# A change to a kernel

A Trainium2 kernel in raw Bass. Each change is traced through the code before it is run; then its result is given, and at the end why.

## The inputs

From the reference program:

~~~python
D_MODEL = 1024
BATCH = 1
SEQ = 1024
DEPTH = 1
POOL_WINDOWS = (2, 4, 8, 16)
POOL_GROUPS = len(POOL_WINDOWS)
POOL_WIDTH = D_MODEL
POOL_GROUP_DIM = POOL_WIDTH // POOL_GROUPS
SSM_EXPAND = 2
SSM_INNER = SSM_EXPAND * D_MODEL
SSM_HEAD_DIM = 64
SSM_HEADS = SSM_INNER // SSM_HEAD_DIM
SSM_GROUPS = 8
SSM_HEADS_PER_GROUP = SSM_HEADS // SSM_GROUPS
SSM_STATE = 128
SSM_CONV = 4
SSM_CHUNK = 128
SSM_CONV_DIM = SSM_INNER + 2 * SSM_GROUPS * SSM_STATE
SSM_NORM_GROUP = SSM_INNER // SSM_GROUPS
N_BRANCHES = 2
SPLITS = (
    POOL_WIDTH,
    POOL_WIDTH + SSM_INNER,
    POOL_WIDTH + SSM_INNER + SSM_CONV_DIM,
    POOL_WIDTH + SSM_INNER + SSM_CONV_DIM + SSM_HEADS,
    POOL_WIDTH + SSM_INNER + SSM_CONV_DIM + SSM_HEADS + D_MODEL,
)
IN_COLS = POOL_WIDTH + SSM_INNER + SSM_CONV_DIM + SSM_HEADS + N_BRANCHES * D_MODEL
PEER_HEADS = 8
PEER_KEYS = 128
PEER_EXPERTS = PEER_KEYS * PEER_KEYS
PEER_QUERY = 256
PEER_HALF = PEER_QUERY // 2
PEER_TOPK = 16
def setup_inputs(seed: int = 0) -> dict:
    key = jax.random.key(seed)
    ks = jax.random.split(key, 20)
    f32 = jnp.float32
    nrm = lambda k, shape, scale: jax.random.normal(k, shape, f32) * scale
    dt0 = jnp.exp(jax.random.uniform(ks[6], (DEPTH, SSM_HEADS), f32)
                  * (math.log(0.1) - math.log(0.001)) + math.log(0.001))
    return {
        "x": nrm(ks[0], (BATCH, SEQ, D_MODEL), 1.0),
        "w_in": nrm(ks[1], (DEPTH, D_MODEL, IN_COLS), D_MODEL ** -0.5),
        "pool_w": nrm(ks[2], (DEPTH, POOL_GROUPS, POOL_GROUP_DIM, POOL_GROUP_DIM), POOL_GROUP_DIM ** -0.5),
        "pool_scale": 1.0 + nrm(ks[3], (DEPTH, POOL_WIDTH), 0.02),
        "conv_w": nrm(ks[4], (DEPTH, SSM_CONV, SSM_CONV_DIM), SSM_CONV ** -0.5),
        "conv_b": nrm(ks[5], (DEPTH, SSM_CONV_DIM), 0.02),
        "dt_bias": dt0 + jnp.log(-jnp.expm1(-dt0)),
        "a_log": jnp.log(jax.random.uniform(ks[7], (DEPTH, SSM_HEADS), f32, 1.0, 16.0)),
        "d_skip": 1.0 + nrm(ks[8], (DEPTH, SSM_HEADS), 0.02),
        "ssm_norm_w": 1.0 + nrm(ks[9], (DEPTH, SSM_INNER), 0.02),
        "ssm_out": nrm(ks[10], (DEPTH, SSM_INNER, D_MODEL), SSM_INNER ** -0.5),
        "w_out": nrm(ks[11], (DEPTH, D_MODEL, D_MODEL), D_MODEL ** -0.5 * DN_BETA),
        "ln1_g": 1.0 + nrm(ks[12], (DEPTH, D_MODEL), 0.02),
        "ln1_b": nrm(ks[13], (DEPTH, D_MODEL), 0.02),
        "w_q": nrm(ks[14], (DEPTH, D_MODEL, PEER_HEADS * PEER_QUERY), D_MODEL ** -0.5),
        "sub_keys": nrm(ks[15], (DEPTH, 2, PEER_KEYS, PEER_HALF), PEER_HALF ** -0.5),
        "expert_u": nrm(ks[16], (DEPTH, PEER_EXPERTS, D_MODEL), D_MODEL ** -0.5),
        "expert_v": nrm(ks[17], (DEPTH, PEER_EXPERTS, D_MODEL), DN_BETA),
        "ln2_g": 1.0 + nrm(ks[18], (DEPTH, D_MODEL), 0.02),
        "ln2_b": nrm(ks[19], (DEPTH, D_MODEL), 0.02),
    }
def setup_inputs(seed=0):
    import zlib
    import numpy as np
    out = dict(_drawn_inputs(seed))
    spreads = {}
    factors = {'pool_scale': 3.237, 'd_skip': 3.517, 'ssm_norm_w': 2.791, 'ln2_g': 2.907, 'ln2_b': 2.842}
    for name, (base, spread) in spreads.items():
        noise = np.random.default_rng([zlib.crc32(name.encode()), seed]).standard_normal(out[name].shape)
        drawn = base * np.exp(spread * noise) if base else spread * noise
        out[name] = __import__('jax').numpy.asarray(drawn.astype(out[name].dtype))
    for name, factor in factors.items():
        out[name] = (out[name] * factor).astype(out[name].dtype)
    return out
~~~

## The kernel

This version passes the check below. Parts that the changes do not touch are left out, as marked.

~~~python
from contextlib import ExitStack
import concourse.bass as bass
from concourse import mybir
ALU = mybir.AluOpType
ACT = mybir.ActivationFunctionType
AX = mybir.AxisListType
F32 = mybir.dt.float32
I32 = mybir.dt.int32
U32 = mybir.dt.uint32
BF16 = mybir.dt.bfloat16
ds = bass.ds
P = 128
SEQ = 1024
D = 1024
KD = D // P
T = 256
NT = T // P
CHUNK = (1, 1, 2, 2, 2)
NC = len(CHUNK)
TILES = SEQ // P
FIRST = [sum(CHUNK[:c]) for c in range(NC + 1)]
WINDOWS = (2, 4, 8, 16)
HALO = 16
INNER = 2 * D
HEADS = 32
HD = 64
GROUPS = 8
HG = HEADS // GROUPS
GW = HG * HD
TAPS = 4
PH = 8
KEYS = 128
TOPK = 16
UNITS = NT * PH
CANDIDATES = ((1, 0, 0, 8), (1, 1, 0, 4), (0, 0, 2, 6), (0, 1, 2, 2),
              (1, 0, 8, 8), (1, 1, 4, 4), (0, 0, 8, 8), (0, 1, 4, 4), (1, 2, 2, 3), (0, 2, 3, 2), (1, 3, 3, 1))
FIRST_CAND = sum(n for _, _, _, n in CANDIDATES[:4])
NCAND = sum(n for _, _, _, n in CANDIDATES)
EXPERTS = KEYS * KEYS
ALPHA = 2.0 ** 0.25
EPS = 1e-5
NEG = -1e30
LOWEST = -3.4028234663852886e38
RING = 4
AJ = 4
BA, BC, BW, BD = 8 * AJ, 12, 4, 8
BLOCKS = BA + BC + BW + BD
MA, MC, MW, MD = 12, 8, 4, 8
TA, TW, TD = 12, 4, 8
ROWS = 12
DIAGS = 8
HALF = P // 2
LEAD = 28
PAIRED = 800
GROUP = 4
LEAD2 = 7
WIDE = 10
AHEAD = 5
TILE = PH * TOPK
PAIRS = TILES * TILE
WIDTHS = ((128, 28, 16, 42, 24), (40, 6, 6, 12, 12), (88, 16, 10, 34, 32), (124, 26, 16, 40, 38), (128, 28, 16, 42, 42))
EARLY = 24
BEGIN = [EARLY + sum(map(sum, WIDTHS[1:c])) - (0 if c else sum(WIDTHS[0])) for c in range(NC)]
END = EARLY + sum(map(sum, WIDTHS[1:]))
PA, PC, PW, PD = 32, 7, 16, 42
ATC = AJ * PA
ATW = ATC + 4 * PC
ATD = ATW + PW
EDGES = (0, ATC, ATW, ATD, ATD + PD, ATD + 2 * PD)
def step(c, off):
    stage = max(n for n in range(5) if EDGES[n] <= max(off, 0))
    length = EDGES[stage + 1] - EDGES[stage]
    return BEGIN[c] + sum(WIDTHS[c][:stage]) + (off - EDGES[stage]) * WIDTHS[c][stage] // length
def position(p):
    c = max(c for c in range(NC) if BEGIN[c] <= p)
    at = p - BEGIN[c]
    for stage, width in enumerate(WIDTHS[c]):
        if at < width:
            return c, EDGES[stage] + at * (EDGES[stage + 1] - EDGES[stage]) // width
        at -= width
def step_of_v(q):
    if q >= PAIRED:
        return q + LEAD2
    return min(q + LEAD, PAIRED)
DECAYS = (7, 8, 10, 11)
CONV = (0, 1, 3, 4)
FILL = 3
def made_main(c, m):
    if CHUNK[c] == NT:
        return True
    if m < AJ * MA:
        return m % MA not in DECAYS[2:]
    return not AJ * MA + MC + 2 <= m < AJ * MA + MC + 4
def made_turn(c, m):
    if m < AJ * TA:
        return not (c < FILL and m % TA in CONV or CHUNK[c] < NT and m % TA in (6, 9))
    return CHUNK[c] == NT or not AJ * TA + 2 <= m < AJ * TA + 4
def ordinals(made, n):
    table, total = [], 0
    for c in range(NC):
        table.append([])
        for m in range(n):
            table[c].append(total)
            total += made(c, m)
    return table + [[total]]
MAIN_AT = ordinals(made_main, AJ * MA + MC + MW + MD)
TURN_AT = ordinals(made_turn, AJ * TA + TW + TD)
def where(q):
    tile = q // TILE
    c = max(c for c in range(NC) if FIRST[c] <= tile)
    return c, tile - FIRST[c], q // TOPK - FIRST[c] * PH
def share_of_pe(p):
    if p >= END:
        return 0.6
    c, off = position(p)
    if off < ATC:
        return SHARES[c][0] if off % PA >= 19 else 0.0
    if off < ATW:
        return 0.0
    if off < ATD:
        return SHARES[c][1]
    return SHARES[c][2] if off < ATD + 30 else SHARES[c][3]
SHARES = ((0.0, 0.0, 0.0, 0.0), (0.3, 0.7, 1.0, 1.0), (0.3, 0.7, 1.0, 1.0), (0.8, 0.8, 1.0, 1.0), (0.8, 0.8, 1.0, 1.0))
# ... lines 124 to 149 left out
SETTLE = 6
# ... lines 151 to 163 left out
BANKED = spans_of_bank()
ON_PE, ORDER, BOTH = assign_rows()
PLACE = {(table, q): n for n, (table, q, _, _) in enumerate(ORDER)}
SCAN_ROWS, ZY_ROWS = 3, 2
GUESTS = SCAN_ROWS + ZY_ROWS
ENTER, LEAVE = 8, 4
def step_of(n):
    table, q, _, _ = ORDER[n]
    return step_of_v(q) if table else q
def guest_span(c, g):
    begin = step(c, ATW if g < SCAN_ROWS else ATD) + ENTER
    return max(begin, 0), BEGIN[c + 1] - LEAVE if c + 1 < NC else PAIRED + 1
def assign_buffers():
    used, place_of, before, entry = {}, [], [], {}
# ... lines 178 to 193 left out
BUFFER_OF, BEFORE, ENTRY, USED = assign_buffers()
def guests_done(c, by_pe, first, last):
    spans = [range(*guest_span(c, g)) for g in range(GUESTS)]
    return max([ORDER[n][3] for g in range(first, last) for n in USED[ROWS + g]
                if step_of(n) in spans[g] and ORDER[n][2] == by_pe], default=0)
PE_ORDER = [q for q in range(PAIRS) if ON_PE[q]]
PE_NUMBER = {q: n for n, q in enumerate(PE_ORDER)}
def build(nc, x, xt, wblocks, wdt, poolw, pscale, convw, convb, dtb, alog, dskip, normw,
          ln1g, ln1b, ln2g, ln2b, subkt, eu, ev, euv, out):
    with ExitStack() as ctx:
        def sb(name, shape, dt=F32):
            return ctx.enter_context(nc.sbuf_tensor(name, shape, dt))
        def pb(name):
            return ctx.enter_context(nc.psum_tensor(name, [P, 512], F32))
        def sem(name):
            return ctx.enter_context(nc.semaphore(name))
        main = pb("main0"), pb("main1")
        turn = pb("turn0"), pb("turn1")
        hbank = ctx.enter_context(nc.psum_tensor("hbank", [P, D], F32))
        ybank, stbank = hbank[:, 0:512], hbank[:, 512:1024]
# ... lines 214 to 228 left out
        ident, upper, ones = sb("ident", [P, P]), sb("upper", [P, P]), sb("ones", [P, P])
# ... lines 230 to 245 left out
        BT, CT = sb("BT", [P, 2, T]), sb("CT", [P, 2, T])
# ... lines 247 to 252 left out
        merged = sb("merged", [P, KD, T])
        state = sb("state", [P, INNER])
        lexp = sb("lexp", [P, 2, HG, P])
        gps, asb = (lexp[:, b, :, :].rearrange("p h l -> p (h l)").rearrange("p (a t) -> p a t", a=2) for b in range(2))
        pooled = asb
        mm = sb("mm", [P, 2, HG, P])
        praw = mm[:, :, :, :].rearrange("p b h l -> p (b h l)")[:, 0:2 * (HALO + T)].rearrange("p (a t) -> p a t", a=2)
        scr = sb("scr", [P, 4 * (HALO + T)])
        psa, psb = (scr[:, a * 2 * (HALO + T):(a + 1) * 2 * (HALO + T)].rearrange("p (a t) -> p a t", a=2) for a in range(2))
        xd, xdd = (scr[:, a * 2 * GW:(a + 1) * 2 * GW].rearrange("p (b n) -> p b n", b=2) for a in range(2))
        yt1, yt2 = sb("yt1", [P, GW]), sb("yt2", [P, GW])
        NTH = NT * HEADS
        dtv, dte, dtu, dtl = (yt2[:, a * NTH:(a + 1) * NTH] for a in range(4))
        dt_ = sb("dt_", [P, NTH])
        adt = sb("adt", [P, NTH])
        adtc = sb("adtc", [P, NT, 2 * HG])
        nacum, eacum, dst, cdec = (sb(n, [P, NTH]) for n in ("nacum", "eacum", "dst", "cdec"))
        rms = sb("rms", [P, 4])
        rmsr = sb("rmsr", [P, 4])
        late = sb("late", [P, INNER // P * T])
        yT = late[:, :].rearrange("p (k t) -> p k t", k=INNER // P)
        qT = late[:, 0:1024].rearrange("p (b s t) -> p b s t", b=2, s=2)
        ssb = late[:, 1024:2048].rearrange("p (b r n) -> p b r n", b=2, r=4)
        picked = late[:, 2048:2048 + TOPK * NCAND]
        snext = late[:, 3608:3608 + 2 * KEYS].rearrange("p (s n) -> p s n", s=2)
# ... lines 278 to 306 left out
        BOTHS = len(both)
# ... lines 308 to 321 left out
        main_free = sem("main_free")
        w_made = sem("w_made")
        turn_ready = sem("turn_ready")
        turn_free = sem("turn_free")
        conv_raw = sem("conv_raw")
        conv_first, conv_sum, conv_out = sem("conv_first"), sem("conv_sum"), sem("conv_out")
        pool_raw, pool_done = sem("pool_raw"), sem("pool_done")
        dt_proj, dt_abs, dt_exp, dt_u, dt_ln = (sem(n) for n in ("dt_proj", "dt_abs", "dt_exp", "dt_u", "dt_ln"))
        adt_ready, acum_ready, dec_in, dec_ready = (sem(n) for n in ("adt_ready", "acum_ready", "dec_in", "dec_ready"))
        adtc_ready = sem("adtc_ready")
        l_ready = sem("l_ready")
        m_done = sem("m_done")
        h_banked = sem("h_banked")
        y_ready, y_free, st_ready, st_used = sem("y_ready"), sem("y_free"), sem("st_ready"), sem("st_used")
        ddiag_ready, gated = sem("ddiag_ready"), sem("gated")
        rms_sqrt, rms_rstd = sem("rms_sqrt"), sem("rms_rstd")
        yn_ready = sem("yn_ready")
        pair_merged = sem("pair_merged")
        ln1_var, ln1_std, h_ready = sem("ln1_var"), sem("ln1_std"), sem("h_ready")
# ... lines 341 to 350 left out
        BANKS = 2
        TURNED = 10
        STATE = 1
        NCONST = 10
        def spread(ap, n):
            s = list(ap.shape)
            return ap.unsqueeze(len(s)).to_broadcast(s + [n])
        def heads(table, t, j, gg):
            return table[:, ds(t * HEADS + j * 2 * HG + gg * HG, HG)]
        def weave(slots, front, per_slot=1, after=0, rest=True):
            for n, _ in enumerate(slots):
                if n >= after:
                    for _ in range(per_slot):
                        next(front, None)
            if rest:
                for _ in front:
                    pass
        def mains(c, m):
            return MAIN_AT[c + m // len(MAIN_AT[0])][m % len(MAIN_AT[0])]
        def turns(c, m):
            return TURN_AT[c + m // len(TURN_AT[0])][m % len(TURN_AT[0])]
        def scans(c, j, s):
            return 2 * AJ * FIRST[c] + 2 * CHUNK[c] * j + s
        def emptied(eng, c, m):
            eng.wait_ge(main_free, mains(c, m) + BANKS)
        def unturned(eng, c, m):
            eng.wait_ge(turn_free, turns(c, m) + BANKS)
        def conv_tile(n):
            return (xs[:, 0:2, :], xs[:, 2:4, :], BT, CT)[n]
        def place(c, x):
            return lambda off: step(c, x + off)
        def row(table, q):
            if q >= PAIRED:
                n = q - PAIRED
                return both[n % BOTHS][:, table * D:(table + 1) * D], both_ready[n % BOTHS], (n // BOTHS + 1) * 16
            r, turns_ = BUFFER_OF[PLACE[table, q]]
            return rows[r], row_ready[r], (turns_ + 1) * 16
        def number(table, q):
            if q >= PAIRED:
                return BOTH[q - PAIRED][2]
            return ORDER[PLACE[table, q]][3]
        def groups_before(q):
            return q // TOPK if q < PAIRED else PAIRED // TOPK + (q - PAIRED) // GROUP
        def rows_of_pe(q):
            return sum(ON_PE[:q])
        block = ctx.enter_context(nc.Block())
        @block.sync
        def _(sp):
            def load_blocks(c, b):
                for r in range(RING):
                    sp.wait_ge(block_done, c * BLOCKS + b + r + 1)
                    sp.dma_start(ring[r][:, :, :], wblocks[ds(b + r, 1), :, :].rearrange("o p (k n) -> (o p) k n", k=KD)
                                 ).then_inc(w_ready[r], 16)
                    if c == 0 and b == 0 and r == 1:
                        load_constants()
            def load_constants():
                for dst_, src in ((wdt_s[:, :, :], wdt), (dtb_s[:, :], dtb.to_broadcast([P, HEADS])),
                                  (a_s[:, :], alog.to_broadcast([P, HEADS])), (cw[:, :, :], convw),
                                  (cbias[:, :], convb), (psc[:, :], pscale), (nw[:, :], normw),
                                  (dsk[:, :], dskip), (subk[:, :, :], subkt),
                                  (lng2[:, :], ln2g.to_broadcast([P, D]))):
                    sp.dma_start(dst_, src).then_inc(const_dma, 16)
            def load_xt(c):
                sp.dma_start(xT[:, :, 0:CHUNK[c] * P], xt[:, :, ds(FIRST[c] * P, CHUNK[c] * P)]).then_inc(xt_ready, 16)
            def superchunk(c):
                for j in range(AJ):
# ... lines 417 to 426 left out
                sp.wait_ge(turn_ready, turns(c, AJ * TA) + TURNED)
                sp.dma_start(xres[:, 0:CHUNK[c], :], x[ds(FIRST[c] * P, CHUNK[c] * P), :].rearrange("(t p) d -> p t d", p=P)).then_inc(xres_ready, 16)
                sp.dma_start(lng1, ln1g.to_broadcast([P, D])).then_inc(xres_ready, 16)
                sp.dma_start(lnb1, ln1b.to_broadcast([P, D])).then_inc(xres_ready, 16)
                for m in range(2):
                    load_blocks(c, BA + 8 + m * 4)
                sp.wait_ge(block_done, c * BLOCKS + BA + BC + RING)
            def rest(c):
                for m in range(2):
                    load_blocks(c, BA + 16 + m * 4)
# ... lines 437 to 444 left out
        def _(pool):
            pool.memset(ones[:, :], 1.0).then_inc(const_made, 1)
            pool.memset(mask[:, :], 0.0).then_inc(const_made, 1)
            pool.wait_ge(const_dma, 16 * NCONST)
            pool.memset(ident[:, :], 0.0).then_inc(const_made, 1)
            pool.wait_ge(const_made, 3)
            pool.affine_select(out=ident[:, :], in_=ident[:, :], compare_op=ALU.not_equal, fill=1.0, base=0,
# ... lines 452 to 456 left out
            pool.iota(iota[:, :], pattern=[[EXPERTS, NCAND]], base=0, channel_multiplier=0,
                      allow_small_or_imprecise_dtypes=True).then_inc(const_made, 1)
            for w in range(4):
                pool.iota(pfix[:, w, :], pattern=[[1, 16]], base=1, channel_multiplier=0,
                          allow_small_or_imprecise_dtypes=True).then_inc(const_made, 1)
            for n, (table, q, _, _) in enumerate(ORDER):
                (c, _, u), k = where(q), q % TOPK
# ... lines 464 to 478 left out
            for n, (q, _, _) in enumerate(BOTH):
                (c, _, u), k = where(q), q % TOPK
                r = n % BOTHS
                if n == 0:
                    pool.wait_ge(block_done, NC * BLOCKS + RING)
                    pool.wait_ge(idx_ready, NC * 2)
                if n == RING + 4:
                    pool.wait_ge(row_free, guests_done(NC - 1, False, SCAN_ROWS, GUESTS))
                    pool.wait_ge(row_free_pe, guests_done(NC - 1, True, SCAN_ROWS, GUESTS))
                if n == WIDE:
                    pool.wait_ge(row_free, sum(not by_pe for _, _, by_pe, _ in ORDER))
# ... lines 490 to 497 left out
        def _(pe):
            def block_in(c, turns, n):
                pe.wait_ge(w_ready[n % RING], (c * (BLOCKS // RING) + turns + n // RING + 1) * 16)
                return ring[n % RING]
            def bank(c, m, n):
                pe.wait_ge(main_free, mains(c, m + n) + 1)
                return main[mains(c, m + n) % BANKS]
            def turn_bank(c, m, n):
                pe.wait_ge(turn_free, turns(c, m + n) + 1)
                return turn[turns(c, m + n) % BANKS]
            def channels(c, dst_, w, src):
                tc = CHUNK[c] * P
                for ct in range(2):
                    for k in range(KD):
                        last = pe.matmul(dst_[:, ct * tc:(ct + 1) * tc], w[:, k, ct * P:(ct + 1) * P], src[:, k, 0:tc],
                                         start=(k == 0), stop=(k == KD - 1))
                return last
            def tokens(c, dst_, w, src):
                for t in range(CHUNK[c]):
                    for k in range(KD):
                        last = pe.matmul(dst_[:, t * 256:(t + 1) * 256], src[:, k, t * P:(t + 1) * P], w[:, k, :],
                                         start=(k == 0), stop=(k == KD - 1))
                return last
            def dt_product(c):
                pe.wait_ge(xt_ready, (c + 1) * 16)
                pe.wait_ge(st_used, scans(c, 0, 0) + STATE)
                for t in range(CHUNK[c]):
                    for k in range(KD):
                        last = pe.matmul(stbank[:, 256 + t * HEADS:256 + (t + 1) * HEADS], xT[:, k, t * P:(t + 1) * P],
                                         wdt_s[:, k, :], start=(k == 0), stop=(k == KD - 1))
                last.then_inc(dt_proj, 1)
            def dt_sums(c):
                pe.wait_ge(adt_ready, c + 1)
                nth = CHUNK[c] * HEADS
                pe.matmul(stbank[:, 320:320 + nth], upper[:, :], adt[:, 0:nth], start=True, stop=True)
                pe.matmul(stbank[:, 384:384 + nth], ones[:, :], adt[:, 0:nth], start=True, stop=True).then_inc(acum_ready, 1)
            def scan_scores(c, j, s):
                t, gg = s // 2, s % 2
                lbank = bank(c, j * MA, DECAYS[s])
                pe.matmul(lbank[:, :], ident_short[:, :], mask4, start=True, stop=False,
                          skip_group_check=True)
                for h in range(HG):
                    last = pe.matmul(lbank[:, h * P:(h + 1) * P],
                                     adtc[:, t, gg * HG + h:gg * HG + h + 1].to_broadcast([P, P]), upper[:, :],
                                     start=False, stop=(h == HG - 1), skip_group_check=True)
                last.then_inc(l_ready, 1)
            def scan_outputs(c, j, s):
                t, gg = s // 2, s % 2
                n = scans(c, j, s)
                pe.wait_ge(m_done, n + 3)
                pe.wait_ge(y_free, n + 1)
                if s >= 2:
                    pe.wait_ge(st_used, n - 1 + STATE)
                if s == 0:
                    pe.wait_ge(ddiag_ready, c * AJ + j + 1)
                pe.matmul(ybank[:, GW:2 * GW], CT[:, gg, t * P:(t + 1) * P],
                          state[:, ds(j * 2 * GW + gg * GW, GW)], start=True, stop=False, skip_group_check=True)
                for ct in range(2):
                    pe.matmul(ybank[:, ct * P:(ct + 1) * P], xs[:, 2 * gg + ct, t * P:(t + 1) * P],
                              ddiag[:, 2 * gg + ct, :], start=False, stop=False, skip_group_check=True)
                for h in range(HG):
                    last = pe.matmul(ybank[:, h * HD:(h + 1) * HD], mm[:, s % 2, h, :],
                                     xd[:, s % 2, h * HD:(h + 1) * HD], start=False, stop=(h == HG - 1),
                                     skip_group_check=True)
                last.then_inc(y_ready, 1)
                pe.wait_ge(st_used, n + STATE)
                pe.matmul(stbank[:, 0:GW], btok[:, t, gg * P:(gg + 1) * P], xdd[:, s % 2, :],
                          start=True, stop=True).then_inc(st_ready, 1)
            def convolve(c, j, n):
                pe.wait_ge(conv_raw, (c - FILL) * 4 * AJ + j * 4 + n + 1)
                dst_ = turn_bank(c, j * TA, CONV[n])
                tc = CHUNK[c] * P
                for ct in range(2):
                    for k in range(TAPS):
                        last = pe.matmul(dst_[:, ct * tc:(ct + 1) * tc], cdiag[:, ct, k, :], craw[:, n % 2, ct, k:k + tc],
                                         start=(k == 0), stop=(k == TAPS - 1))
                last.then_inc(turn_ready, 1)
# ... lines 575 to 591 left out
            def until(p):
                nonlocal at
                while at < PAIRS and step_of_v(at) < p:
                    if ON_PE[at]:
                        sum_row(at)
                    at += 1
# ... lines 598 to 616 left out
            def front_a2(c, j):
# ... lines 618 to 634 left out
                for t in range(nt):
                    for ct in range(2):
                        last = pe.transpose(dst_[:, t * 256 + ct * P:t * 256 + (ct + 1) * P],
                                            BT[:, ct, t * P:(t + 1) * P], ident[:, :])
                last.then_inc(turn_ready, 1)
                for t in range(nt):
                    dst_ = turn_bank(c, j * TA, 8 + t)
                    for gg in range(2):
                        last = pe.matmul(dst_[:, gg * P:(gg + 1) * P], BT[:, gg, t * P:(t + 1) * P],
                                         CT[:, gg, t * P:(t + 1) * P], start=True, stop=True)
                    last.then_inc(turn_ready, 1)
                pe.wait_ge(adtc_ready, c * AJ + j + 1)
                unturned(pe, c, j * TA + 8)
                scan_scores(c, j, 0)
                for s in range(2 * nt):
                    if s < 2 * nt - 1:
                        scan_scores(c, j, s + 1)
                    until(o((22, 25, 28, 30)[s]))
                    if c and j == 0 and s == 0:
                        pe.wait_ge(row_free, number(0, BEGIN[c] - 1))
                    scan_outputs(c, j, s)
# ... lines 656 to 658 left out
            def front_a3(c, j):
                until(step(c, (j + 1) * PA + 3))
                pe.wait_ge(yn_ready, c * AJ + j + 1)
                for gg in range(2):
                    dst_ = turn_bank(c, j * TA, 10 + gg)
                    for ct in range(2):
                        for t in range(CHUNK[c]):
                            last = pe.transpose(dst_[:, (ct * CHUNK[c] + t) * P:(ct * CHUNK[c] + t + 1) * P],
                                                yg[:, t, gg * GW + ct * P:gg * GW + (ct + 1) * P], ident[:, :])
                    last.then_inc(turn_ready, 1)
# ... lines 669 to 716 left out
                def query(i, hh):
                    w = block_in(c, (BA + BC + BW) // RING + i, hh)
                    dst_ = bank(c, AJ * MA + MC + MW + i * 4, hh)
                    channels(c, dst_, w, hT).then_inc(block_done, 1)
                def score(i, hh):
                    emptied(pe, c, AJ * MA + MC + MW + i * 4 + hh + 1)
                    dst_ = turn_bank(c, AJ * TA + TW + i * 4, hh)
                    for t in range(CHUNK[c]):
                        for side in range(2):
                            n = t * 2 + side
                            last = pe.matmul(dst_[:, n * KEYS:(n + 1) * KEYS], qT[:, hh % 2, side, t * P:(t + 1) * P],
                                             subk[:, side, :], start=True, stop=True)
                    last.then_inc(turn_ready, 1)
# ... lines 730 to 794 left out
        def _(act):
            def filled(c, blocks, m):
                act.wait_ge(block_done, c * BLOCKS + blocks + RING)
                return main[mains(c, m) % BANKS]
            def turned(c, m, n):
                act.wait_ge(turn_ready, turns(c, m + n) + 1 + TURNED)
                return turn[turns(c, m + n) % BANKS]
# ... lines 802 to 816 left out
            def conv_weights(c, j, n):
                if c < FILL:
                    return
                for ct in range(2):
                    for k in range(TAPS):
                        last = act.activation(cdiag[:, ct, k, :], ident[:, :], ACT.Copy,
                                              scale=cw[:, ds(j * 8 + n * 2 + ct, 1), k:k + 1].rearrange("p a b -> p (a b)"))
                last.then_inc(conv_raw, 1)
            def raw_conv(c, j, n):
# ... lines 826 to 837 left out
                if c < FILL:
                    last.then_inc(conv_first, 1)
            def front_dt(c, part):
                nth = CHUNK[c] * HEADS
                if part == 0:
                    act.wait_ge(dt_abs, c + 1)
                    act.activation(dte[:, 0:nth], dte[:, 0:nth], ACT.Exp).then_inc(dt_exp, 1)
                elif part == 1:
                    act.wait_ge(dt_u, c + 1)
                    act.activation(dtl[:, 0:nth], dtu[:, 0:nth], ACT.Ln).then_inc(dt_ln, 1)
                else:
                    act.wait_ge(dec_in, c + 1)
                    act.activation(dst[:, 0:nth], dst[:, 0:nth], ACT.Exp)
                    act.activation(eacum[:, 0:nth], stbank[:, 320:320 + nth], ACT.Exp)
                    act.activation(cdec[:, 0:nth], stbank[:, 384:384 + nth], ACT.Exp).then_inc(dec_ready, 1)
            at = 0
            def bank_h(n):
                c, first, p, _ = BANKED[n]
                of, t, _ = where(p)
                act.wait_ge(h_ready, p // TILE + 1)
                if first:
                    act.wait_ge(y_free, 2 * AJ * (FIRST[c] + CHUNK[c]) + 1)
                    act.wait_ge(st_used, 2 * AJ * (FIRST[c] + CHUNK[c]) + STATE)
                    act.drain()
                else:
                    act.wait_ge(row_free, number(0, BANKED[n - 1][3] - 1))
                for half in range(2):
                    last = act.copy(hbank[:, half * 512:(half + 1) * 512], hb[of % 2][:, t, half * 512:(half + 1) * 512])
                last.then_inc(h_banked, 1)
            def gelu(q, n):
                b, k = q // TOPK % 2, q % TOPK
                if q >= PAIRED:
                    act.wait_ge(dot_done, q + n - PAIRED)
                else:
                    act.wait_ge(row_free, number(0, q + n - 1))
                act.activation(hgel[:, b, k:k + n], hdot[:, b, k:k + n], ACT.Gelu).then_inc(gelu_ready, 1)
            def diagonal(q):
                n, g = PE_NUMBER[q], q // TOPK
                act.wait_ge(hact_ready, groups_before(q) + 1)
                if n >= DIAGS:
                    act.wait_ge(row_free_pe, n - DIAGS + 1)
                act.activation(vdiag[:, n % DIAGS, :], spots[:, :], ACT.Copy,
                               scale=hact[:, g % 2, q % TOPK:q % TOPK + 1]).then_inc(vdiag_ready, 1)
            def tile_std(t):
                act.wait_ge(ln2_var, t + 1)
                act.activation(pstd[:, :], pstd[:, :], ACT.Sqrt).then_inc(ln2_std, 1)
            def tile_out(t):
                act.wait_ge(out_ready, t + 1)
                act.dma_start(out[ds(t * P, P), :], acc[t % 2][:, :]).then_inc(out_done, 16)
            def until(p):
                nonlocal at
# ... lines 889 to 914 left out
            def front_a1(c, j):
# ... lines 916 to 920 left out
                if c and j == 0:
                    act.wait_ge(row_free, guests_done(c - 1, False, 0, GUESTS))
                    if guests_done(c - 1, True, 0, GUESTS):
                        act.wait_ge(row_free_pe, guests_done(c - 1, True, 0, GUESTS))
                act.copy(praw[:, :, HALO:HALO + tc], src).then_inc(main_free, 1)
                act.copy(praw[:, :, 0:HALO], tail)
# ... lines 927 to 929 left out
                src = filled(c, j * 8 + 2, j * MA + 1)[:, 0:2 * tc].rearrange("p (a t) -> p a t", a=2)
                act.activation(gps[:, :, 0:tc], src, ACT.Sigmoid).then_inc(main_free, 1)
                if j:
                    until(o(5))
# ... lines 934 to 946 left out
            def silu_z(c, j, g):
                nt = CHUNK[c]
                src = filled(c, j * 8 + 7 + g, j * MA + 6 + 3 * g)[:, 0:nt * GW].rearrange("p (t n) -> p t n", t=nt)
                act.activation(zs[:, 0:nt, g * GW:(g + 1) * GW], src, ACT.Silu).then_inc(main_free, 1)
            def front_a2(c, j):
                o = place(c, j * PA)
# ... lines 953 to 972 left out
                for t in range(nt):
                    act.copy(xtok[:, t, :], turned(c, j * TA, 5 + t)[:, :]).then_inc(turn_free, 1)
                act.copy(btok[:, 0:nt, :], turned(c, j * TA, 7)[:, 0:nt * 256].rearrange("p (t n) -> p t n", t=nt)
                         ).then_inc(turn_free, 1)
                until(o(20))
                for t in range(nt):
                    act.copy(cbs[:, 2 * t:2 * t + 2, :],
                             turned(c, j * TA, 8 + t)[:, 0:2 * P].rearrange("p (g l) -> p g l", g=2)).then_inc(turn_free, 1)
            def decays(c, j, s):
                n = scans(c, j, s)
                act.wait_ge(l_ready, n + 1)
                act.wait_ge(m_done, n + 1)
                t, gg = s // 2, s % 2
                lbank = main[mains(c, j * MA + DECAYS[s]) % BANKS]
                for h in range(HG):
                    last = act.activation(lexp[:, s % 2, h, :], lbank[:, h * P:(h + 1) * P], ACT.Exp,
                                          bias=nacum[:, ds(t * HEADS + j * 2 * HG + gg * HG + h, 1)])
                last.then_inc(main_free, 1)
            def front_a3(c, j):
                o = place(c, j * PA)
                steps = 2 * CHUNK[c]
                for s in range(steps):
# ... lines 995 to 999 left out
                for s in range(steps):
                    act.wait_ge(gated, scans(c, j, s) + 1)
                    act.activation(yT[:, j * 4 + s, 0:GW], yg[:, s // 2, (s % 2) * GW:(s % 2 + 1) * GW], ACT.Square,
                                   accum_out=rms[:, s:s + 1])
# ... lines 1004 to 1011 left out
            def turned_y(c, j):
                tc = CHUNK[c] * P
                for gg in range(2):
                    src = turned(c, j * TA, 10 + gg)
                    for ct in range(2):
                        k = j * 4 + gg * 2 + ct
                        last = act.activation(yT[:, ds(k, 1), 0:tc], src[:, ct * tc:(ct + 1) * tc].unsqueeze(1), ACT.Copy,
                                              scale=nw[:, ds(k, 1)])
                    last.then_inc(turn_free, 1)
# ... lines 1021 to 1051 left out
            def front_d(c):
                def query(i, hh):
                    tc = CHUNK[c] * P
                    src = filled(c, BA + BC + BW + i * 4 + hh + 1, AJ * MA + MC + MW + i * 4 + hh
                                 )[:, 0:2 * tc].rearrange("p (a t) -> p a t", a=2)
                    act.copy(qT[:, hh % 2, :, 0:tc], src).then_inc(main_free, 1)
                def score(i, hh):
                    n = 2 * CHUNK[c]
                    src = turned(c, AJ * TA + TW + i * 4, hh)[:, 0:n * KEYS].rearrange("p (a n) -> p a n", a=n)
                    act.wait_ge(topk_done, c * PH + i * 4 + hh + 1)
                    act.copy(ssb[:, hh % 2, 0:n, :], src).then_inc(turn_free, 1)
                def exps(i):
                    act.wait_ge(sm_in, c * 2 + i + 1)
                    all_ = bex[:, 0:4 * CHUNK[c], :]
                    act.activation(all_, all_, ACT.Exp).then_inc(sm_exp, 1)
# ... lines 1067 to 1110 left out
                exps(1)
            act.dma_start(lnb2[:, :], ln2b.to_broadcast([P, D])).then_inc(out_done, 16)
            act.sem_inc(main_free, BANKS)
            act.sem_inc(turn_free, BANKS)
# ... lines 1115 to 1129 left out
        def _(dve):
            def front_dt(c):
# ... lines 1132 to 1143 left out
                dve.wait_ge(dt_exp, c + 1)
                dve.tensor_scalar(u, e, 1.0, None, ALU.add).then_inc(dt_u, 1)
                dve.drain()
                dve.tensor_scalar(dt, u, -1.0, None, ALU.add)
# ... lines 1148 to 1156 left out
                dve.drain()
                dve.scalar_tensor_tensor(out=dt, in0=v, scalar=0.0, in1=l, op0=ALU.max, op1=ALU.add)
                dve.drain()
                dve.tensor_tensor(ad.rearrange("p (t h) -> p t h", t=nt), dt.rearrange("p (t h) -> p t h", t=nt),
                                  a_s[:, :].unsqueeze(1).to_broadcast([P, nt, HEADS]), ALU.mult).then_inc(adt_ready, 1)
                yield
                dve.wait_ge(acum_ready, c + 1)
                dve.tensor_scalar(na, stbank[:, 320:320 + nth], -1.0, None, ALU.mult)
                dve.drain()
                dve.tensor_tensor(de, stbank[:, 384:384 + nth], na, ALU.add).then_inc(dec_in, 1)
                yield
                dve.wait_ge(dec_ready, c + 1)
                dve.tensor_tensor(de, de, dt, ALU.mult)
                dve.drain()
            def pooling(c, j, first):
                dve.wait_ge(pool_raw, c * AJ + j + 1)
                if c and j == 0 and guests_done(c - 1, True, 0, GUESTS):
                    dve.wait_ge(row_free_pe, guests_done(c - 1, True, 0, GUESTS))
                tc = CHUNK[c] * P
                E = HALO + tc
                src, dst_, reach = praw, psa, 1
# ... lines 1178 to 1198 left out
            def convolution(c, j, n):
# ... lines 1200 to 1202 left out
                for k in range(TAPS - 1):
                    for ct in range(2):
                        w = cw[:, ds(j * 8 + n * 2 + ct, 1), k:k + 1].rearrange("p a b -> p (a b)")
                        last = dve.scalar_tensor_tensor(out=dst_[:, ct, :], in0=craw[:, n % 2, ct, k:k + tc], scalar=w,
                                                        in1=dst_[:, ct, :], op0=ALU.mult, op1=ALU.add)
                    if k < TAPS - 2:
                        dve.drain()
                last.then_inc(conv_sum, 1)
                yield
            def merge_pool(c, j):
                unturned(dve, c, j * TA + 3)
                tc = CHUNK[c] * P
                dve.tensor_tensor(merged[:, ds(j * 2, 2), 0:tc], asb[:, :, 0:tc], gps[:, :, 0:tc], ALU.mult)
                for t in range(CHUNK[c]):
                    last = dve.tensor_copy(adtc[:, t, :], adt[:, ds(t * HEADS + j * 2 * HG, 2 * HG)])
                last.then_inc(adtc_ready, 1)
                yield
            def scan_pre(c, j, s):
                t, gg = s // 2, s % 2
                n = scans(c, j, s)
                xv = xtok[:, t, gg * GW:(gg + 1) * GW].rearrange("p (h d) -> p h d", h=HG)
                dve.tensor_tensor(xd[:, s % 2, :].rearrange("p (h d) -> p h d", h=HG), xv,
                                  spread(heads(dt_, t, j, gg), HD), ALU.mult)
                dve.tensor_tensor(xdd[:, s % 2, :].rearrange("p (h d) -> p h d", h=HG), xv,
                                  spread(heads(dst, t, j, gg), HD), ALU.mult)
                yield
                emptied(dve, c, j * MA + DECAYS[s] + 1)
                dve.tensor_tensor(mm[:, s % 2, :, :], lexp[:, s % 2, :, :],
                                  cbs[:, s, :].unsqueeze(1).to_broadcast([P, HG, P]), ALU.mult).then_inc(m_done, 1)
                yield
            def scan_post(c, j, s):
# ... lines 1234 to 1243 left out
                dve.drain()
                dve.tensor_tensor(yt1[:, :], yt1[:, :], ybank[:, 0:GW], ALU.add).then_inc(y_free, 1)
                dve.wait_ge(st_ready, n + 1)
                dve.tensor_tensor(st, st, stbank[:, 0:GW], ALU.add).then_inc(st_used, 1)
                yield
                dve.drain()
                y = yg[:, t, gg * GW:(gg + 1) * GW]
                if s == 1:
                    emptied(dve, c, j * MA + 10)
                dve.tensor_tensor(y, yt1[:, :], zs[:, t, gg * GW:(gg + 1) * GW], ALU.mult).then_inc(gated, 1)
                yield
            def rms_scale(c, j):
                steps = 2 * CHUNK[c]
                yield
                dve.wait_ge(rms_sqrt, c * AJ + j + 1)
                dve.reciprocal(rmsr[:, 0:steps], rms[:, 0:steps]).then_inc(rms_rstd, 1)
                yield
            def scan(c, j):
                unturned(dve, c, j * TA + 8)
                yield from scan_pre(c, j, 0)
                steps = 2 * CHUNK[c]
                for s in range(steps):
                    if s < steps - 1:
                        yield from scan_pre(c, j, s + 1)
                    yield from scan_post(c, j, s)
                yield from rms_scale(c, j)
            def front_pair(c, q):
                tc = CHUNK[c] * P
                g, m = (a[:, q % 2, :, :].rearrange("p a b -> p (a b)")[:, 0:2 * tc].rearrange("p (a t) -> p a t", a=2)
                        for a in (lexp, mm))
                dst_ = merged[:, 2 * q:2 * q + 2, 0:tc]
                emptied(dve, c, AJ * MA + 2 * q + 2)
                dve.tensor_tensor(m, m, g, ALU.mult)
                dve.drain()
                dve.tensor_tensor(dst_, dst_, m, ALU.add).then_inc(pair_merged, 1)
                yield
            def front_w(c):
                for t in range(CHUNK[c]):
# ... lines 1282 to 1292 left out
                    dve.drain()
                    dve.tensor_scalar(lstd[:, t:t + 1], mv[:, t, 1:2], EPS, None, ALU.add).then_inc(ln1_var, 1)
                    yield
                    dve.wait_ge(ln1_std, FIRST[c] + t + 1)
# ... lines 1297 to 1328 left out
            def candidates(c):
# ... lines 1330 to 1363 left out
                dve.tensor_tensor(bex[:, 0:n_u, :], bm[:, 0:n_u, :], bm[:, 0:n_u, 0:1].to_broadcast([P, n_u, TOPK]),
                                  ALU.subtract).then_inc(sm_in, 1)
                dve.drain()
                yield
            def pick(u, units, k, n):
                shape = [P, units, 8, n]
                apart = picked[:, 0:units * 8 * n]
                at_ = posf[:, u:u + units, k:k + 8].unsqueeze(3).to_broadcast(shape)
                expert = candi[:, u:u + units, 0:n].unsqueeze(2).to_broadcast(shape)
                dve.tensor_tensor(apart.bitcast(I32).rearrange("p (u k n) -> p u k n", u=units, k=8), expert, at_, ALU.subtract)
                dve.drain()
                dve.tensor_reduce(self_[:, u:u + units, k:k + 8],
                                  apart.bitcast(U32).rearrange("p (u k n) -> p u k n", u=units, k=8), AX.X, ALU.min)
                dve.drain()
# ... lines 1378 to 1400 left out
            def front_d(c, i):
                for hh in range(4):
                    yield from side_topk(c, i, hh)
                yield from candidates(c)
                yield from choose(c, i)
# ... lines 1406 to 1418 left out
            def weights(q, n):
                g, k = divmod(q, TOPK)
                b = g % 2
                c, _, u = where(q)
                dve.wait_ge(gelu_ready, groups_before(q) + 1)
                dve.tensor_tensor(hact[:, b:b + 1, k:k + n], hgel[:, b:b + 1, k:k + n],
                                  gate[c % 2][:, ds(u, 1), k:k + n], ALU.mult).then_inc(hact_ready, 1)
            summed = weighed = 0
            def sum_row(q):
# ... lines 1428 to 1437 left out
                dve.scalar_tensor_tensor(out=a, in0=r, scalar=hact[:, g % 2, k:k + 1],
                                         in1=a, op0=ALU.mult, op1=ALU.add).then_inc(row_free, 1)
                summed = number(1, q)
            def start_tile(t):
                c, at, _ = where(t * TILE)
                h = hb[c % 2][:, at, :]
                dve.wait_ge(out_done, max(t, 1) * 16)
                dve.tensor_scalar(acc[t % 2][:, :], h, ALPHA, None, ALU.mult)
                dve.drain()
            def finish_tile(t):
# ... lines 1448 to 1461 left out
                dve.drain()
                dve.tensor_scalar(pstd[:, :], pmv[:, 1:2], EPS, None, ALU.add).then_inc(ln2_var, 1)
                yield
                yield
# ... lines 1466 to 1500 left out
            def until(p):
                nonlocal at
                for o in range(at, p):
                    pair(o)
                at = max(at, p)
            def weave(p, front, steps):
                nonlocal at
                start, done = at, 0
                for o in range(start, p):
                    pair(o)
                    while done * (p - start) < (o + 1 - start) * steps:
                        next(front, None)
                        done += 1
                at = max(at, p)
                for _ in front:
                    pass
# ... lines 1517 to 1519 left out
            dve.sem_inc(topk_done, 2)
            dve.memset(eps[:, :], EPS)
            dve.memset(ctail[:, :, :], 0.0)
            dve.memset(ptail[:, :, :], 0.0)
            dve.memset(state[:, :], 0.0)
            dve.drain()
            dve.wait_ge(const_made, 11)
            dve.tensor_copy(ident_short[:, :], ident[:, :])
            dve.tensor_tensor(spots[:, :], ident[:, 0:HALF], ident[:, HALF:P], ALU.add)
            dve.tensor_copy(mask_short[:, :], mask[:, :])
            for w in range(4):
                dve.tensor_scalar(pfix[:, w, :], pfix[:, w, :], float(WINDOWS[w]), None, ALU.min)
            dve.drain()
            dve.reciprocal(pfix[:, :, :], pfix[:, :, :])
            dve.drain()
            for w in range(4):
                dve.tensor_scalar(pfix[:, w, :], pfix[:, w, :], float(WINDOWS[w]), None, ALU.mult)
            dve.wait_ge(const_dma, 16 * NCONST)
            dve.wait_ge(a_made, 1)
# ... lines 1539 to 1576 left out
_OUT = (1, SEQ, D)
def kernel(**inputs):
# ... lines 1579 to 1585 left out
    def blk(w, col):
        return w[:, col:col + 256].reshape(KD, P, 256).transpose(1, 0, 2).reshape(P, KD * 256)
# ... lines 1588 to 1597 left out
    def by_block(v):
        v = v.reshape(-1, 4096)
        cols = []
        for j in range(AJ):
            for c0 in (512 * j, 512 * j + 256, INNER + 256 * j, INNER + D + 256 * j):
                cols += [v[:, c0:c0 + P], v[:, c0 + P:c0 + 2 * P]]
        return np.stack(cols, 0).transpose(2, 0, 1)
# ... lines 1605 to 1624 left out
    args = [nc.dram_tensor(k, v.shape, mybir.dt.from_np(v.dtype), kind="ExternalInput").ap() for k, v in arrays.items()]
    args.append(nc.dram_tensor("h_out", (SEQ, D), F32, kind="ExternalOutput").ap())
# ... lines 1627 to 1630 left out
~~~

## The check

Each version is built for the chip and then run in the instruction-level simulator with its race detector on. The run must end, and the outputs must be finite and agree with the reference within bounds. A version can fail by a data race, a semaphore race, a deadlock, NaN or inf, wrong values, a read of memory that it has not written, or a refusal by the build. The simulator fills memory that was never written with NaN and refuses most reads of bytes that still belong to an earlier tile.

## Change 1, to the kernel above

~~~diff
--- before.py
+++ after.py
@@ -262,10 +262,11 @@
         xd, xdd = (scr[:, a * 2 * GW:(a + 1) * 2 * GW].rearrange("p (b n) -> p b n", b=2) for a in range(2))
         yt1, yt2 = sb("yt1", [P, GW]), sb("yt2", [P, GW])
         NTH = NT * HEADS
+        CUT = 3 * HEADS
         dtv, dte, dtu, dtl = (yt2[:, a * NTH:(a + 1) * NTH] for a in range(4))
         dt_ = sb("dt_", [P, NTH])
         adt = sb("adt", [P, NTH])
-        adtc = sb("adtc", [P, NT, 2 * HG])
+        cuts, which = sb("cuts", [P, NT, P], BF16), sb("which", [P, HEADS], BF16)
         nacum, eacum, dst, cdec = (sb(n, [P, NTH]) for n in ("nacum", "eacum", "dst", "cdec"))
         rms = sb("rms", [P, 4])
         rmsr = sb("rmsr", [P, 4])
@@ -328,7 +329,7 @@
         pool_raw, pool_done = sem("pool_raw"), sem("pool_done")
         dt_proj, dt_abs, dt_exp, dt_u, dt_ln = (sem(n) for n in ("dt_proj", "dt_abs", "dt_exp", "dt_u", "dt_ln"))
         adt_ready, acum_ready, dec_in, dec_ready = (sem(n) for n in ("adt_ready", "acum_ready", "dec_in", "dec_ready"))
-        adtc_ready = sem("adtc_ready")
+        cuts_ready, pool_merged = sem("cuts_ready"), sem("pool_merged")
         l_ready = sem("l_ready")
         m_done = sem("m_done")
         h_banked = sem("h_banked")
@@ -530,16 +531,22 @@
                 pe.wait_ge(adt_ready, c + 1)
                 nth = CHUNK[c] * HEADS
                 pe.matmul(stbank[:, 320:320 + nth], upper[:, :], adt[:, 0:nth], start=True, stop=True)
-                pe.matmul(stbank[:, 384:384 + nth], ones[:, :], adt[:, 0:nth], start=True, stop=True).then_inc(acum_ready, 1)
+                pe.matmul(stbank[:, 384:384 + nth], ones[:, :], adt[:, 0:nth], start=True, stop=True)
+                pe.wait_ge(y_free, scans(c, 0, 0) + 1)
+                for t in range(CHUNK[c]):
+                    for part in range(3):
+                        last = pe.matmul(ybank[part * HEADS:(part + 1) * HEADS, t * P:(t + 1) * P],
+                                         adt[:, t * HEADS:(t + 1) * HEADS], upper[:, :], start=True, stop=True)
+                last.then_inc(acum_ready, 1)
             def scan_scores(c, j, s):
                 t, gg = s // 2, s % 2
                 lbank = bank(c, j * MA, DECAYS[s])
                 pe.matmul(lbank[:, :], ident_short[:, :], mask4, start=True, stop=False,
                           skip_group_check=True)
                 for h in range(HG):
-                    last = pe.matmul(lbank[:, h * P:(h + 1) * P],
-                                     adtc[:, t, gg * HG + h:gg * HG + h + 1].to_broadcast([P, P]), upper[:, :],
-                                     start=False, stop=(h == HG - 1), skip_group_check=True)
+                    head = j * 2 * HG + gg * HG + h
+                    last = pe.matmul(lbank[:, h * P:(h + 1) * P], which[0:CUT, head:head + 1].to_broadcast([CUT, P]),
+                                     cuts[0:CUT, t, :], start=False, stop=(h == HG - 1), skip_group_check=True)
                 last.then_inc(l_ready, 1)
             def scan_outputs(c, j, s):
                 t, gg = s // 2, s % 2
@@ -643,7 +650,7 @@
                         last = pe.matmul(dst_[:, gg * P:(gg + 1) * P], BT[:, gg, t * P:(t + 1) * P],
                                          CT[:, gg, t * P:(t + 1) * P], start=True, stop=True)
                     last.then_inc(turn_ready, 1)
-                pe.wait_ge(adtc_ready, c * AJ + j + 1)
+                pe.wait_ge(cuts_ready, c + 1)
                 unturned(pe, c, j * TA + 8)
                 scan_scores(c, j, 0)
                 for s in range(2 * nt):
@@ -858,6 +865,8 @@
                 if first:
                     act.wait_ge(y_free, 2 * AJ * (FIRST[c] + CHUNK[c]) + 1)
                     act.wait_ge(st_used, 2 * AJ * (FIRST[c] + CHUNK[c]) + STATE)
+                    if c + 1 < NC:
+                        act.wait_ge(cuts_ready, c + 2)
                     act.drain()
                 else:
                     act.wait_ge(row_free, number(0, BANKED[n - 1][3] - 1))
@@ -982,6 +991,8 @@
                 n = scans(c, j, s)
                 act.wait_ge(l_ready, n + 1)
                 act.wait_ge(m_done, n + 1)
+                if s == 0:
+                    act.wait_ge(pool_merged, c * AJ + j + 1)
                 t, gg = s // 2, s % 2
                 lbank = main[mains(c, j * MA + DECAYS[s]) % BANKS]
                 for h in range(HG):
@@ -1165,6 +1176,19 @@
                 dve.drain()
                 dve.tensor_tensor(de, stbank[:, 384:384 + nth], na, ALU.add).then_inc(dec_in, 1)
                 yield
+                sums, rest = ybank[:, 0:nt * P], yt1[:, 0:nt * P]
+                cut = cuts[:, 0:nt, :].rearrange("p t l -> p (t l)")
+                mid, low = slice(HEADS, 2 * HEADS), slice(2 * HEADS, CUT)
+                dve.tensor_copy(cut[0:CUT, :], sums[0:CUT, :])
+                dve.drain()
+                dve.tensor_tensor(rest[0:CUT, :], sums[0:CUT, :], cut[0:CUT, :], ALU.subtract)
+                dve.drain()
+                dve.tensor_copy(cut[mid, :], rest[mid, :])
+                dve.tensor_copy(cut[low, :], rest[low, :])
+                dve.drain()
+                dve.tensor_tensor(rest[low, :], rest[low, :], cut[low, :], ALU.subtract)
+                dve.drain()
+                dve.tensor_copy(cut[low, :], rest[low, :]).then_inc(cuts_ready, 1)
                 dve.wait_ge(dec_ready, c + 1)
                 dve.tensor_tensor(de, de, dt, ALU.mult)
                 dve.drain()
@@ -1212,10 +1236,8 @@
             def merge_pool(c, j):
                 unturned(dve, c, j * TA + 3)
                 tc = CHUNK[c] * P
-                dve.tensor_tensor(merged[:, ds(j * 2, 2), 0:tc], asb[:, :, 0:tc], gps[:, :, 0:tc], ALU.mult)
-                for t in range(CHUNK[c]):
-                    last = dve.tensor_copy(adtc[:, t, :], adt[:, ds(t * HEADS + j * 2 * HG, 2 * HG)])
-                last.then_inc(adtc_ready, 1)
+                dve.tensor_tensor(merged[:, ds(j * 2, 2), 0:tc], asb[:, :, 0:tc], gps[:, :, 0:tc], ALU.mult
+                                  ).then_inc(pool_merged, 1)
                 yield
             def scan_pre(c, j, s):
                 t, gg = s // 2, s % 2
@@ -1526,6 +1548,9 @@
             dve.wait_ge(const_made, 11)
             dve.tensor_copy(ident_short[:, :], ident[:, :])
             dve.tensor_tensor(spots[:, :], ident[:, 0:HALF], ident[:, HALF:P], ALU.add)
+            dve.tensor_tensor(yt1[:, 0:HEADS], ident[:, 0:HEADS], ident[:, HEADS:2 * HEADS], ALU.add)
+            dve.drain()
+            dve.tensor_tensor(which[:, :], yt1[:, 0:HEADS], ident[:, 2 * HEADS:CUT], ALU.add)
             dve.tensor_copy(mask_short[:, :], mask[:, :])
             for w in range(4):
                 dve.tensor_scalar(pfix[:, w, :], pfix[:, w, :], float(WINDOWS[w]), None, ALU.min)
~~~

### Trace

1. The diff, hunk by hunk.
- Allocations: `CUT = 96`; `adtc` goes; `cuts` [P, 2, 128] BF16 and `which` [P, 32] BF16 come.
- Semaphores: `adtc_ready` goes; `cuts_ready` and `pool_merged` come.
- `dt_sums`: a wait on `y_free`, then 3 products per tile into `ybank`; `acum_ready` moves to the last.
- `scan_scores`: each head product becomes `which` column times `cuts`.
- `front_a2` on PE: waits for `cuts_ready` c+1.
- `bank_h`: a wait for `cuts_ready` c+2 when c+1 < NC.
- `decays`: a wait on `pool_merged` at s == 0.
- DVE `front_dt`: the three-way split, through `yt1`.
- `merge_pool`: loses the `adtc` copies and increments `pool_merged`.
- DVE prelude: builds `which` through `yt1`.

2. Space. `adtc` held 2·8·4 = 64 bytes per partition. `cuts` holds 512 and `which` 64, so the growth is 512 bytes per partition. Many allocations are left out, so the total cannot be formed.

3. Value of the new product. With lhsT = `adt[:, t*32:(t+1)*32]` (K=128, M=32) and rhs `upper` (N=128), the output [32, 128] holds the cumulative sum of head h at token l. It goes to partitions 0, 32 and 64. `which[p, h]` is `ident[p,h] + ident[p,32+h] + ident[p,64+h]`, that is 1 for p = h, h+32, h+64. The broadcast stationary [96, 128] times `cuts[0:96, t, :]` adds three pieces of head h into all 128 rows. The old product gave the same matrix: `adt` broadcast over rows against `upper`. The head index is j·8 + gg·4 + h; for j=3, gg=1, h=3 it is 31, inside 32. The old slice `t*HEADS + j*2*HG`, then gg·HG + h, names the same head.

4. Are the pieces right? Every row of 0:96 first gets bf16(sum), and `rest` gets sum − hi. Mid rows become bf16(rest). Low rows become bf16(rest), then rest −= cut, then bf16 of that. Rows 0:32 keep hi, 32:64 have mid, 64:96 low. Together that is about 24 bits, summed in fp32. A drain stands between each dependent pair; the two copies after the second drain touch different partitions. Values hold.

5. Operand legality. Output starts 0, 32 and 64 are the column-tile positions that the Trainium skill allows. `sums` in PSUM with `cut` in SBUF gives one PSUM tensor input. `rest[low]` and `cut[low]` both start at partition 64, the same quadrant, so the VectorE hang condition is not met. Stationary and moving are both BF16. The bank also takes `ident_short` with `mask4` before them, and the output stays fp32.

6. Accumulation bits in `ybank`. Each new matmul uses `start=True, stop=True`, so it overwrites; different t have disjoint columns and nothing accumulates across. Could the leftover bits hurt `scan_outputs`? Its first matmul writes `ybank[:, GW:2*GW]` with `start=True`, M=128, which clears all four quadrants of the bank; the `ddiag` products then overwrite columns 0:256. Clean.

7. Who else holds `ybank` at `dt_sums(c)`? `pe.wait_ge(y_free, scans(c, 0, 0) + 1)`: c=0 asks for 1, the same count `scan_outputs` asks for at n=0, so an initial increment exists (its line is left out). c=1 asks 2·4·1+1 = 9; c=4 asks 2·4·6+1 = 49. `scan_post` increments at its last `ybank` read, `ybank[:, 0:GW]`, so previous reads are over. `dt_product` already waits on `st_used` for the same scans, which DVE increments after `y_free`; the new wait adds no cycle.

8. `acum_ready` now sits on a later matmul. The skill says matmuls complete in program order, so the increment also covers columns 320 and 384 of `stbank`. DVE waits for it before reading either bank. While DVE reads `ybank`, ACT may read `stbank`: these are the two different banks of `hbank`. PE's next scan write to `ybank` follows `pe.wait_ge(cuts_ready, c + 1)`. No collision.

9. Could ACT's h copy overwrite the sums? In `bank_h`, the first copy after chunk c waits `cuts_ready` ≥ c+2, which is `front_dt(c+1)`. The final increment comes after all PSUM reads with drains between. For c=4, c+1 = NC and no later dt exists. That closes the race.

10. Can that wait deadlock? It needs DVE to reach the split of chunk c+1 before a DVE pair that waits for `h_banked`. The split sits after a `yield` following `dec_in`. The old code already needs ACT's reads of `stbank` in part 2 ahead of `bank_h`, since nothing else kept h off columns 320 and 384. `pair` and `spans_of_bank` are left out, so the DVE order is not proved; no printed line shows a cycle.

11. Overwriting `cuts` for c+1 while PE still reads those of c? The write follows `acum_ready` c+2, incremented by a PE matmul behind a wait for all of chunk c's `y_free`; each of those needs its own scores finished. `adt` has only PE as a reader on another engine now, and that reader is done at `acum_ready`.

12. What did `adtc_ready` also order? `gps` and `asb` alias `lexp`. DVE reads them in `merge_pool`; ACT overwrites `lexp` in `decays`. Formerly `l_ready` implied the merge. Now `act.wait_ge(pool_merged, c * AJ + j + 1)` at s == 0 carries it, and s=1 to 3 follow on ACT's queue. Counts: one increment per (c, j), 1 up to 20. `xd` and `mm` over `scr` and `praw` are written by DVE itself after the merge. Deadlock here? PE used to wait for the same merge before `l_ready`, so ACT waited for it already.

13. `yt1`. In the prelude it is written, drained and read; `ident` is covered by `const_made` 11. In `front_dt` it is 256 columns, and nt·P is at most 256. Its other printed user is `scan_post`, also DVE. The last `yt1` read, the multiply by `zs`, comes after `y_free`, but on the same queue, with a drain before `rest` is written; `dtv` to `dtl` are views of `yt2`. The guest rows' placement is left out. `which` is read by PE only after `cuts_ready`, with drains behind its write.

14. Weighing: values, banks, removed waits and counts all close. The riskiest access is ACT's write of `hbank` against DVE's new read of `ybank`, closed by `act.wait_ge(cuts_ready, c + 2)`. What is left is the unseen DVE order around that wait, and the 512 bytes of space. The forecast is a pass.

Verdict before the run: it passes the check (chance of passing: 80 in 100).

### Result

The version passed the check. It also gave the right result on a Trainium2 chip.

## Why change 1 passed

A near version failed with a data race:

~~~text
RaceCondition: Single-core race (core 0)
WRITE(lexp) without proper synchronization with prior op READ(lexp) which is DVE instruction #68, but this WRITE is only synchronized with DVE instructions through #67.
Prior Instruction I-23466 : DVE TensorTensor wait:S[turn_free]>=3 out=[dt.float32@merged_set:[[2048, 128], [256, 2], [1, 128]]] in=[dt.float32@lexp_set+512:[[1024, 128], [256, 2], [1, 128]], dt.float32@lexp_set:[[1024, 128], [256, 2], [1, 128]]] op=AluOpType.mult 
[cut]
~~~

From that version to this one:

~~~diff
--- before.py
+++ after.py
@@ -330,5 +330,5 @@
         dt_proj, dt_abs, dt_exp, dt_u, dt_ln = (sem(n) for n in ("dt_proj", "dt_abs", "dt_exp", "dt_u", "dt_ln"))
         adt_ready, acum_ready, dec_in, dec_ready = (sem(n) for n in ("adt_ready", "acum_ready", "dec_in", "dec_ready"))
-        cuts_ready = sem("cuts_ready")
+        cuts_ready, pool_merged = sem("cuts_ready"), sem("pool_merged")
         l_ready = sem("l_ready")
         m_done = sem("m_done")
@@ -992,4 +992,6 @@
                 act.wait_ge(l_ready, n + 1)
                 act.wait_ge(m_done, n + 1)
+                if s == 0:
+                    act.wait_ge(pool_merged, c * AJ + j + 1)
                 t, gg = s // 2, s % 2
                 lbank = main[mains(c, j * MA + DECAYS[s]) % BANKS]
@@ -1235,5 +1237,6 @@
                 unturned(dve, c, j * TA + 3)
                 tc = CHUNK[c] * P
-                dve.tensor_tensor(merged[:, ds(j * 2, 2), 0:tc], asb[:, :, 0:tc], gps[:, :, 0:tc], ALU.mult)
+                dve.tensor_tensor(merged[:, ds(j * 2, 2), 0:tc], asb[:, :, 0:tc], gps[:, :, 0:tc], ALU.mult
+                                  ).then_inc(pool_merged, 1)
                 yield
             def scan_pre(c, j, s):
~~~

The decisive place is the shared memory of `lexp`: `gps` and `asb` are views of it. `merge_pool` reads both on DVE, and `decays` later overwrites `lexp` on ACT.

In the kernel before the change, the `adtc` copies followed the merge. PE waited for `adtc_ready` before `scan_scores`, so ACT's wait on `l_ready` also covered the merge. The change removes that chain, because `cuts_ready` is incremented in `front_dt`.

The near version's message names the merge: inputs `lexp_set+512` and `lexp_set`, output `merged_set`. Its wait `S[turn_free]>=3` equals `turns(0, 3) + BANKS` = 1 + 2, so it is c=0, j=0. The merge is DVE #68, and the write was ordered only through #67. The other wait, `m_done` ≥ n + 1, does not reach it, as at s == 0 it is met by increments made before the merge.

Here the merge increments `pool_merged`, and `act.wait_ge(pool_merged, c * AJ + j + 1)` holds ACT at s == 0. Later scans follow on the same queue. The rule, that a write on one engine needs a wait that covers the other engine's reader, comes from the message and from the skill pages' account of independent engines.

The trace in hindsight. The forecast was right. Step 12 decided it: it found the ordering that left with `adtc_ready` and closed it with the `pool_merged` wait, whose values run from 1 to 20. The near version's race confirms that this ordering was needed. 

Steps 2, 7, 10 and 13 met left-out lines: the space total, the initial `y_free` increment, the DVE order around `bank_h`, and the guest rows. The build and simulator run settle these for the checker, and the chip gave the right result. Whether the `cuts_ready` wait in `bank_h` is strictly needed was not run.

To carry over. When a change deletes a semaphore whose increment came after other work on its engine, list every earlier read that it ordered, aliased views included, and find the new wait for each before the memory is overwritten.
